# A change to a kernel

A Trainium2 kernel in Tile. Each change is traced through the code before it is run; then its result is given, and at the end why.

## The inputs

From the reference program:

~~~python
D_MODEL = 1024
BATCH = 1
SEQ = 512
DEPTH = 2
F_WIDTH = D_MODEL
F_GROUP_DIM = 128
F_GROUPS = F_WIDTH // F_GROUP_DIM
RET_HEADS = 4
RET_DK = D_MODEL // RET_HEADS
RET_DV = D_MODEL // RET_HEADS
RET_QK = RET_HEADS * RET_DK
RET_V = RET_HEADS * RET_DV
CHUNK = 128
ROPE_BASE = 10000.0
DECAY_OFFSET_FWD = 0.0
DECAY_OFFSET_BWD = 0.5
D_FF = 2816
CONV_WIDTH = 3
N_MOD = 6
EPS = 1e-6
IN_SIZES = (F_WIDTH, RET_QK, RET_QK, RET_V, RET_V, D_MODEL, D_MODEL)
D_IN = F_WIDTH + 2 * RET_QK + 2 * RET_V + 2 * D_MODEL
DEPTH_2 = 1
CTX_LEN = 256
GRID_W = 64
N_MOD_2 = 9
M_HEADS = 4
M_HD = 128
M_W = M_HEADS * M_HD
CONV_W = 3
POOL_WINDOWS = (2, 4, 8, 16)
POOL_GROUPS = len(POOL_WINDOWS)
POOL_W = 512
POOL_GW = POOL_W // POOL_GROUPS
MIX_W = M_W + POOL_W
M_COLS = 3 * M_W + 4 * M_HEADS
IN_COLS = M_COLS + POOL_W
_drawn_inputs = setup_inputs
def setup_inputs(seed=0):
    out = dict(first_inputs(seed))
    for name, value in second_inputs(seed + 1).items():
        if name != "x":
            out[name + "_2"] = value
    return out
def setup_inputs(seed=0):
    import zlib
    import numpy as np
    out = dict(_drawn_inputs(seed))
    spreads = {}
    factors = {'norm1_g': 6.387,
     'norm2_g': 5.009,
     'conv_b': 5.343,
     'conv_b_2': 3.691,
     'i_bias_2': 8.0,
     'head_norm_2': 4.978}
    for name, (base, spread) in spreads.items():
        noise = np.random.default_rng([zlib.crc32(name.encode()), seed]).standard_normal(out[name].shape)
        drawn = base * np.exp(spread * noise) if base else spread * noise
        out[name] = __import__('jax').numpy.asarray(drawn.astype(out[name].dtype))
    for name, factor in factors.items():
        out[name] = (out[name] * factor).astype(out[name].dtype)
    return out
~~~

## The kernel

This version passes the check below. Parts that the changes do not touch are left out, as marked.

~~~python
import math
from contextlib import ExitStack
import numpy as np
import concourse.bass as bass
import concourse.tile as tile
from concourse import mybir
from concourse._compat import with_exitstack
from concourse.masks import make_identity
F32 = mybir.dt.float32
F32R = mybir.dt.float32r
BF16 = mybir.dt.bfloat16
I32 = mybir.dt.int32
AF = mybir.ActivationFunctionType
ALU = mybir.AluOpType
PSUM = bass.MemoryType.PSUM
P = 128
D = 1024
KD = D // P
S = 512
DEPTH = 2
DFF = 2816
NPAIR = DFF // P
HEADS = 4
CTX = 256
T2 = CTX + S
EPS = 1e-6
# ... lines 27 to 29 left out
HALVES = [(0, 256), (256, 512)]
RGUESS = 1596981248.0
RA, RB, RC, RD = -3.957985960161154, 4.58417016965793, -0.8428823065236795, 1.486394837158597
LEAD = 0.3741598747514828
WMAX = 1056
COLS = [
# ... lines 36 to 40 left out
COFF = {}
# ... lines 42 to 45 left out
NCOLS = _o
@with_exitstack
def tile_two_blocks(ctx: ExitStack, tc: tile.TileContext, I, out):
    nc = tc.nc
    pe, act, dve, pool_e, sp = nc.tensor, nc.scalar, nc.vector, nc.gpsimd, nc.sync
    cst = ctx.enter_context(tc.tile_pool(name="cst", bufs=1))
    xp = ctx.enter_context(tc.tile_pool(name="xp", bufs=1))
    wp = ctx.enter_context(tc.tile_pool(name="wp", bufs=4))
    hp = ctx.enter_context(tc.tile_pool(name="hp", bufs=8))
    tp = ctx.enter_context(tc.tile_pool(name="tp", bufs=6))
    crs = ExitStack()
    crp = crs.enter_context(tc.tile_pool(name="crp", bufs=1, side="right"))
    pp = ctx.enter_context(tc.tile_pool(name="pp", bufs=6, space=PSUM))
    sp_ = ctx.enter_context(tc.tile_pool(name="spp", bufs=2, space=PSUM))
    dp = ctx.enter_context(tc.tile_pool(name="dp", bufs=1, space=bass.MemoryType.DRAM))
    uid = [0]
    def nm(s):
        uid[0] += 1
        return f"{s}_{uid[0]}"
    def T(n=S, tag="t", pool=None, dt=F32, p=P, bufs=None):
        t = (pool or tp).tile([p, n], dt, tag=tag, name=nm(tag), bufs=bufs)
        return t
    def PS(n=S, tag="mm"):
        pool = pp if tag == "mm" else sp_
        return pool.tile([P, 512], F32, tag=tag, name=nm(tag))[:, :n]
    def f(ap):
        return ap.bitcast(F32)
    ident = cst.tile([P, P], F32, name="ident")
    make_identity(nc, ident)
    identL = cst.tile([P, P], F32, name="identL")
    dve.tensor_scalar(identL, ident, LEAD, None, op0=ALU.mult)
    meanc = cst.tile([P, 3], F32, name="meanc")
# ... lines 78 to 80 left out
    zero = cst.tile([1, P], BF16, name="zero")
    dve.memset(zero, 0.0)
    def col(name, i):
        o = COFF[name] + i
        return cols[:, o:o + 1]
    bgq = []
    bgr = [0.0, 0.0]
    def wload(src, n, p=P, eng=None, per=1):
        raw = wp.tile([P, WMAX], F32, tag="raw", name=nm("raw"), bufs=4)
        sp.dma_start(raw[:p, :n] if per == 1 else raw[:p, :n].rearrange("p (m c) -> p m c", m=per), src)
        w = wsplit(raw[:p, :n], n, p, eng)
        bgr[0] += bgr[1]
        while bgr[0] >= 1.0:
            bgr[0] -= 1.0
            if bgq:
                bgq.pop(0)()
        return w
    def wsplit(raw, n, p=P, eng=None):
        hi = wp.tile([P, WMAX], F32R, tag="whi", name=nm("whi"))
        lo = wp.tile([P, WMAX], F32R, tag="wlo", name=nm("wlo"))
        act.activation(hi[:p, :n], raw, AF.Copy)
        (eng or dve).tensor_tensor(lo[:p, :n], raw, f(hi[:p, :n]), op=ALU.subtract)
        return hi[:p, :n], lo[:p, :n]
    def whold(src, n, slots):
        raw = wp.tile([P, WMAX], F32, tag="raw", name=nm("raw"), bufs=4)
        sp.dma_start(raw[:, :n], src)
        hi, lo = slots()
        act.activation(hi, raw[:, :n], AF.Copy)
        dve.tensor_tensor(lo, raw[:, :n], f(hi), op=ALU.subtract)
        return hi, lo
    def wk(w, k, width=P):
        return w[0][:, k * width:(k + 1) * width], w[1][:, k * width:(k + 1) * width]
    def split(src, hi, lo, eng=None):
        act.activation(hi, src, AF.Copy)
        (eng or dve).tensor_tensor(lo, src, f(hi), op=ALU.subtract)
    def mm(outs, ws, first=True, last=True, more=False):
        if more:
            first = False
        n = len(ws)
        for k, (wh, wl) in enumerate(ws):
            for ps, r in outs:
                pe.matmul(ps, lhsT=wh, rhs=r[k][0], start=first and k == 0, stop=False, skip_group_check=more)
                pe.matmul(ps, lhsT=wh, rhs=r[k][1], start=False, stop=False, skip_group_check=more)
            for ps, r in outs:
                pe.matmul(ps, lhsT=wl, rhs=r[k][0], start=False, stop=last and k == n - 1,
                          skip_group_check=more)
    def rsqrt_small(m, n, tag="sy"):
# ... lines 128 to 144 left out
    def mean_sq(parts, n):
        nt = n // P
        pm = PS(nt, "sm")
        pe.matmul(pm, lhsT=zero, rhs=zero[:, 0:nt], start=True, stop=False)
        for i, (sq, mc) in enumerate(parts):
            for t in range(nt):
                pe.matmul(pm[:, t:t + 1], lhsT=sq[:, t * P:(t + 1) * P], rhs=meanc[:, mc:mc + 1],
                          start=False, stop=i == len(parts) - 1 and t == nt - 1)
        return pm
    def bcast(y, n):
        pr = PS(n, "sm")
        for t in range(n // P):
            pe.matmul(pr[:, t * P:(t + 1) * P], lhsT=y[:, t:t + 1].to_broadcast([P, P]), rhs=identL,
                      start=True, stop=True)
        return pr
    def rstd_bcast(parts, n):
        return bcast(rsqrt_small(mean_sq(parts, n), n // P), n)
    def sumsq(tiles, n, scale=None, tail=2, na=1):
        both = T() if scale else T(S, "acc", bufs=1)
        parts = [both[:, i * n:(i + 1) * n] for i in range(na)]
        for k, t in enumerate(tiles):
# ... lines 166 to 181 left out
    def cut(tiles, c):
        return [t[:, c[0]:c[1]] for t in tiles]
    def hslots(n, tags=("hh", "hl"), pool=None):
        return [((pool or hp).tile([P, n], F32R, tag=tags[0], name=nm(tags[0]), bufs=8),
                 (pool or hp).tile([P, n], F32R, tag=tags[1], name=nm(tags[1]), bufs=8)) for _ in range(KD)]
    def scale_shift(tiles, R, G, SH, h, c):
        n = c[1] - c[0]
        for k, t in enumerate(tiles):
            hi, lo = h[k][0][:, c[0]:c[1]], h[k][1][:, c[0]:c[1]]
            tt = T()[:, :n]
            dve.scalar_tensor_tensor(tt, t, G(k), R, op0=ALU.mult, op1=ALU.mult)
            act.activation(hi, tt, AF.Identity, bias=SH(k))
            dve.scalar_tensor_tensor(lo, tt, SH(k), f(hi), op0=ALU.add, op1=ALU.subtract)
    def norm_part(tiles, c, G, SH, h, tail=1):
        xs = cut(tiles, c)
        R = rstd_bcast(sumsq(xs, c[1] - c[0], tail=tail), c[1] - c[0])
        scale_shift(xs, R, G, SH, h, c)
    def silu_row(src, pool):
        b = pool.tile([P, D], F32, tag="crow", name=nm("crow"))
        sg = wp.tile([P, WMAX], F32, tag="raw", name=nm("csig"), bufs=4)[:, :D]
        sp.dma_start(b, src.to_broadcast([P, D]))
        act.activation(sg, b, AF.Sigmoid)
        dve.tensor_tensor(b, b, sg, op=ALU.mult)
        return b
    def modcols(src, dsts, idx, raws=None):
        for n_, i in enumerate(idx):
            if raws:
                raw = raws[n_]
            else:
                raw = wp.tile([P, WMAX], F32, tag="raw", name=nm("ada"), bufs=4)
# ... lines 212 to 218 left out
    def drain_bg(rate):
        while bgq:
            bgq.pop(0)()
        bgr[1] = rate
    def mcols(r, c):
        return [(hi[:, c[0]:c[1]], lo[:, c[0]:c[1]]) for hi, lo in r]
    def mtiles(srcs, rhs, parts, ws=None, mid=None):
        ws = ws or [wload(s_, D) for s_ in srcs]
        pss = [PS() for _ in srcs]
        for c in parts:
            for w, ps in zip(ws, pss):
                mm([(ps[:, c[0]:c[1]], mcols(rhs, c))], [wk(w, k) for k in range(KD)])
                if mid and ps is pss[1]:
                    mid()
                    mid = None
        return pss
    def whole(hl, n):
        t = T()[:, :n]
        dve.tensor_tensor(t, f(hl[0]), f(hl[1]), op=ALU.add)
        return t
    def combos(B, slot, out_, ks, n, third=True):
        for k in ks:
            b11, b12 = whole(B[0][k], n), whole(B[1][k], n)
# ... lines 242 to 244 left out
            if third:
                dve.tensor_tensor(b12, b22, b12, op=ALU.subtract)
            t2 = T()[:, :n]
            dve.tensor_tensor(t2, b22, t1, op=ALU.subtract)
            b21 = whole(B[2][k], n)
            dve.tensor_tensor(b21, b21, t2, op=ALU.subtract)
            for i_, t in ((0, t1), (1, t2), (2, b12), (3, b21)):
                if third or i_ != 2:
                    out_[i_].append(slot())
                    split(t, *out_[i_][-1])
    def third(B, out_, n):
        for k in range(4):
            b12, b22 = whole(B[1][k], n), whole(B[3][k], n)
            dve.tensor_tensor(b22, b22, b12, op=ALU.subtract)
            out_[2].append(B[1][k])
            split(b22, *B[1][k])
    def quad_w(srcs):
        ra, rb = (wp.tile([P, WMAX], F32, tag="raw", name=nm("raw"), bufs=4)[:, :D] for _ in (0, 1))
# ... lines 263 to 266 left out
        A = wsplit(ra, D)
        dve.tensor_tensor(rb[:, 0:S], ra[:, 0:S], rb[:, 0:S], op=ALU.subtract)
        dve.tensor_tensor(ra[:, 0:S], w1, ra[:, 0:S], op=ALU.subtract)
        S12 = [wp.tile([P, WMAX], F32R, tag=t_, name=nm(t_)) for t_ in ("whi", "wlo")]
        for i, src in ((1, ra[:, 0:S]), (0, w1)):
            split(src, *(t_[:, i * S:(i + 1) * S] for t_ in S12))
        dve.tensor_tensor(ra[:, S:D], ra[:, S:D], ra[:, 0:S], op=ALU.subtract)
        S3A = wsplit(rb, D)
        S4 = wsplit(ra[:, S:D], S)
        return A, S12, S3A, S4
    def quad(w, B, tc_, n, mid=None):
        T1, T2, T3, T4 = tc_
        B11, _, B21, B22 = B
        A, S12, S3A, S4 = w
        def four(w, o_):
            return [wk(w, 4 * o_ + k) for k in range(4)]
        pa, pb, pc = PS(n), PS(n), PS(n)
        if 2 * n <= S:
            t, u2 = T(), T()[:, n:2 * n]
            s1, u3 = t[:, 0:n], t[:, n:2 * n]
        else:
            s1, u2, u3 = (T()[:, :n] for _ in range(3))
        mm([(pa, B11)], four(A, 0))
        act.activation(s1, pa, AF.Copy)
        mm([(pb, T2)], four(S12, 1))
        dve.tensor_tensor(u2, s1, pb, op=ALU.add)
        mm([(pc, T1)], four(S12, 0))
        mm([(pb, T3)], four(S3A, 0), more=True)
        dve.tensor_tensor(u3, s1, pb, op=ALU.add)
        dve.tensor_tensor(u3, u3, pc, op=ALU.add)
        mm([(pa, B21)], four(A, 1), more=True)
        mm([(pb, T4)], four(S3A, 1), more=True)
        if mid:
            mid()
        dve.tensor_tensor(s1, s1, pb, op=ALU.add)
        mm([(pc, B22)], four(S4, 0), more=True)
        dve.tensor_tensor(u2, u2, pc, op=ALU.add)
        return pa, u2, t if 2 * n <= S else s1, u3
    def head_ws(up, nh):
        return {(j, half): wload(up[half * NPAIR + j], D, eng=pool_e) for j in range(nh) for half in (0, 1)}
    def ffn(segs, up, down, groups, act_fn, sink, fp, bufs, heads, tails, hold=True,
            ws=None, start=None, before_tail=None, mid=None, defer=False, seven=None, ahead=2):
        order = []
        for j in range(NPAIR):
            order.append(("p", 0, j))
            for gi, (a, b) in enumerate(groups[:-1]):
                if min(b + ahead, NPAIR) - 1 == j:
                    order.append(("d", gi, 0))
        hid = {}
        nh, hparts = heads
        first = {}
        ws = ws or head_ws(up, nh)
        ws = {jh: [wk(w, k) for k in range(KD)] for jh, w in ws.items()}
        xs_ = ExitStack()
        xw = None
        for j, half in [(j, half) for j in range(nh) for half in (0, 1)]:
            if (j, half) not in ws:
                xw = xw or xs_.enter_context(tc.tile_pool(name=nm("dw"), bufs=1, side="right"))
                raw = wp.tile([P, WMAX], F32, tag="raw", name=nm("raw"), bufs=4)
                sp.dma_start(raw[:, :D], up[half * NPAIR + j])
                ws[j, half] = []
                for i in (0, 1):
                    hl = [xw.tile([P, S], F32R, name=nm("dw")) for _ in (0, 1)]
                    split(raw[:, i * S:(i + 1) * S], *hl, eng=pool_e)
                    ws[j, half] += [wk(hl, k) for k in range(4)]
        for si, c in hparts:
            for j in range(nh):
                for half in (0, 1):
                    if (j, half, si) not in first:
                        first[j, half, si] = PS(segs[si][0])
                    mm([(first[j, half, si][:, c[0]:c[1]], mcols(segs[si][1], c))],
                       ws[j, half])
                if mid:
                    mid()
# ... lines 341 to 345 left out
        def hid_slots(hl=None):
            hl = hl or [fp.tile([P, total], F32R, tag=t_, name=nm("dh"), bufs=bufs) for t_ in ("dh0", "dl0")]
            at = [sum(n for n, _ in segs[:si]) for si in range(len(segs))]
            return hl, [tuple(t[:, o:o + n] for t in hl) for o, (n, _) in zip(at, segs)]
        some = {}
        def down_w(m, a, b, eng=None):
            nb = (b - a) * P
            per = D // nb
            if per < 2:
                return wload(down[m][:, a * P:b * P], nb, eng=eng)
            if m % per == 0:
                some[a] = wload(down[m:m + per, :, a * P:b * P].rearrange("m p c -> p m c"), per * nb, eng=eng, per=per)
            o = m % per * nb
            return tuple(t[:, o:o + nb] for t in some[a])
        ready = {}
        def quad_prep(j):
            ready[j] = quad_w([up[j], up[NPAIR + j]])
        for at, (kind, gi, j) in enumerate(order):
            coming = None
            if seven and at + 1 < len(order) and order[at + 1][0] == "p" and order[at + 1][2] >= nh + 2:
                coming = lambda j=order[at + 1][2]: quad_prep(j)
            if kind == "p" and seven and nh <= j < nh + 2:
                seven["sums"](j - nh)
            if kind == "p" and seven and j == nh + 2 and "third" in seven:
# ... lines 370 to 401 left out
        held = []
        hs_ = ExitStack()
        if hold:
            tw = hs_.enter_context(tc.tile_pool(name=nm("tw"), bufs=8))
            held = [whold(down[m][:, a * P:b * P], nb,
                          lambda: [tw.tile([P, nb], F32R, tag=t_, name=nm(t_)) for t_ in ("twh", "twl")])
# ... lines 408 to 411 left out
        for ti, (si, c, after) in enumerate(tails):
            def tail_ws(m):
                return held[m] if hold else down_w(m, a, b, pool_e if si else dve)
            def tail_mm(m, w, ps, k0, k1):
                mm([(ps, mcols([hid[j][si] for j in range(a + k0, a + k1)], c))],
                   [wk(w, k) for k in range(k0, k1)], first=k0 == 0, last=k1 == b - a)
# ... lines 418 to 438 left out
    def x_tile(dt=F32):
        return xp.tile([P, KD * S], dt, tag="x", name=nm("xb"))
    def x_cols(t):
        return [t[:, k * S:(k + 1) * S] for k in range(KD)]
# ... lines 443 to 446 left out
    stp = sts.enter_context(tc.tile_pool(name="stp", bufs=6, side="right"))
    def ada_load(i):
        t = stp.tile([P, D], F32, tag="ada", name=nm("ada"))
        sp.dma_start(t, I["adaT"][0][i])
        return t
    ada = {i: ada_load(i) for i in (8, 0)}
    cols = cst.tile([P, NCOLS], F32, name="cols")
    sp.dma_start(cols, I["cols"])
    mods = []
    for l in range(DEPTH):
        raw = cst.tile([P, 48], F32, name=f"modr{l}")
        mod = cst.tile([P, 48], F32, name=f"mod{l}")
        g1 = cst.tile([P, 16], F32, name=f"gm{l}")
        mods.append((raw, mod, g1))
    def mod1(l, idx, raws=None):
        modcols(I["adaT"][l], [(crow, mods[l][0], 48)], idx, raws)
    def fin1(l, a, b):
        raw, mod, gm = mods[l]
        o = COFF["adab"] + l * 48
        dve.tensor_tensor(mod[:, a:b], raw[:, a:b], cols[:, o + a:o + b], op=ALU.add)
        for c0, gname, dst in ((8, "n1g", 0), (32, "n2g", 8)):
            if a <= c0 < b:
                go = COFF[gname] + l * 8
                dve.scalar_tensor_tensor(gm[:, dst:dst + 8], mod[:, c0:c0 + 8], 1.0,
                                         cols[:, go:go + 8], op0=ALU.add, op1=ALU.mult)
    def token_mix(l, h, after, before_tail, ws, mo, mp, mid=None):
        raw, mod, gm = mods[l]
        win = I["winT"][l]
        yr = []
        with tc.tile_pool(name=f"ret{l}", bufs=1) as rp:
            cosT = rp.tile([P, S], F32, name=nm("cosT"))
            sinT = rp.tile([P, S], F32, name=nm("sinT"))
            sp.dma_start(cosT, I["rope_c"])
            sp.dma_start(sinT, I["rope_s"])
            def qk_of(hd):
                srcs = [win[8 + 2 * hd], win[9 + 2 * hd], win[16 + 2 * hd], win[17 + 2 * hd]]
                if hd == 0 and l == 0:
                    return hq["qk0"]
                if hd == 0:
                    return mtiles(srcs, h, HALVES, ws, mid)
                return mtiles(srcs[:2], h, [(0, S)]) + mtiles(srcs[2:], h, [(0, S)])
            def yr_slot():
                return [mp.tile([P, S], F32R, tag=t_, name=nm(t_), bufs=8) for t_ in ("yrh", "yrl")]
            pend = []
            def rot(pss, nme):
                r = []
                for e in (0, 1):
                    m1, m2 = T(), T()
                    dve.tensor_tensor(m1, pss[0], cosT if e == 0 else sinT, op=ALU.mult)
                    dve.tensor_tensor(m2, pss[1], sinT if e == 0 else cosT, op=ALU.mult)
                    dve.tensor_tensor(m1, m1, m2, op=ALU.subtract if e == 0 else ALU.add)
                    hi = rp.tile([P, S], F32R, tag=f"{nme}h{e}", name=nm(nme))
                    lo = rp.tile([P, S], F32R, tag=f"{nme}l{e}", name=nm(nme))
                    split(m1, hi, lo)
                    r.append((hi, lo))
                return r
            def qk_rot(hd, qq=None):
                qk = qq + mtiles([win[16 + 2 * hd], win[17 + 2 * hd]], h, [(0, S)]) if qq else qk_of(hd)
                return rot(qk[:2], "q"), rot(qk[2:], "k")
            q, kk = qk_rot(0)
            for hd in range(HEADS):
                dm = rp.tile([P, 896], F32, tag="dm", name=nm("dm"))
# ... lines 509 to 511 left out
                for lt in range(4):
# ... lines 513 to 523 left out
                    hi = rp.tile([P, 256], F32R, tag="vh", name=nm("vh"), bufs=4)
                    lo = rp.tile([P, 256], F32R, tag="vl", name=nm("vl"), bufs=4)
# ... lines 526 to 531 left out
                def scores(lt):
                    ps = PS()
                    mm([(ps, q)], [(kk[e][0][:, lt * P:(lt + 1) * P], kk[e][1][:, lt * P:(lt + 1) * P])
                                   for e in (0, 1)])
                    t = T()
                    dve.tensor_tensor(t, ps, dm[:, 384 - P * lt:896 - P * lt], op=ALU.mult)
                    hi = rp.tile([P, S], F32R, tag="ph", name=nm("ph"), bufs=3)
                    lo = rp.tile([P, S], F32R, tag="pl", name=nm("pl"), bufs=3)
                    split(t, hi, lo)
                    return hi, lo
                def values(lt, pr):
                    for e in (0, 1):
                        mm([(py[e], [pr])], [(vt[lt][0][:, e * P:(e + 1) * P], vt[lt][1][:, e * P:(e + 1) * P])],
                           first=lt == 0, last=lt == 3)
                sg, prs = [], []
                for e in (0, 1):
# ... lines 548 to 554 left out
                    s_ = rp.tile([P, S], F32, tag=f"sg{e}", name=nm("sg"))
# ... lines 556 to 568 left out
                acc = rp.tile([P, S], F32, tag="acc", name=nm("acc"))
# ... lines 570 to 581 left out
                def norm_head(acc=acc, yg=yg):
                    R = rstd_bcast([(acc, 1)], S)
                    for e in (0, 1):
                        hi, lo = yr_slot()
                        dve.tensor_tensor(yg[e], yg[e], R, op=ALU.mult)
                        split(yg[e], hi, lo)
                        yr.append((hi, lo))
# ... lines 589 to 591 left out
        pq = mo.enter_context(tc.tile_pool(name=f"pq{l}", bufs=1))
        with tc.tile_pool(name=f"fou{l}", bufs=1) as fp:
            gt_ = fp.tile([P, 317], F32, name=nm("dftg"))
            sp.dma_start(gt_, I["dft_g"])
            tabs = []
            for n_ in ("dft_c", "dft_s"):
                raw = wp.tile([P, WMAX], F32, tag="raw", name=nm("raw"), bufs=4)
                sp.dma_start(raw[:, :516], I[n_])
                hi = fp.tile([P, 516], F32R, name=nm("tbh"))
                lo = fp.tile([P, 516], F32R, name=nm("tbl"))
                split(raw[:, :516], hi, lo)
                tabs.append((hi, lo))
            asp = [[fp.tile([P, 8, 2], F32R, name=nm("asp")) for _ in (0, 1)] for st in (0, 1)]
            first_s = fp.tile([P, 8, 2], F32, name=nm("firsts"))
            def seq(outs, src, tab):
                mm([(outs, [(tab[0][:, st * 258:(st + 1) * 258], tab[1][:, st * 258:(st + 1) * 258])
                            for st in (0, 1)])], src)
            def split_bias(ps, bias, p):
                hi = pq.tile([P, 258], F32R, name=nm("pqh"))
                lo = pq.tile([P, 258], F32R, name=nm("pql"))
                if bias is None:
                    split(ps, hi[:p], lo[:p])
                else:
                    act.activation(hi[:p], ps, AF.Identity, bias=bias)
                    dve.scalar_tensor_tensor(lo[:p], ps, bias, f(hi[:p]), op0=ALU.add, op1=ALU.subtract)
                return hi[:p], lo[:p]
            for half in (0, 1):
                uc = fp.tile([P, 4, 258], F32, tag="uc", name=nm("uc"))
                Ue, Uo = [], []
                for g in range(4):
# ... lines 622 to 625 left out
                    ue = fp.tile([P, 256], F32, tag="ue", name=nm("ue"), bufs=5)
                    uo = fp.tile([P, 256], F32, tag="uo", name=nm("uo"), bufs=5)
# ... lines 628 to 632 left out
                for st in (0, 1):
# ... lines 634 to 640 left out
                    for dst, c0 in ((Ac, 0), (As, 65)):
                        hi = fp.tile([P, 4, 63], F32R, tag="ah", name=nm("ah"), bufs=4)
                        lo = fp.tile([P, 4, 63], F32R, tag="al", name=nm("al"), bufs=4)
# ... lines 644 to 650 left out
                first = fp.tile([P, 2], F32, tag="first", name=nm("first"), bufs=2)
# ... lines 652 to 662 left out
            first = fp.tile([P, 2], F32, tag="first", name=nm("first"), bufs=2)
# ... lines 664 to 667 left out
        with tc.tile_pool(name=f"mrg{l}", bufs=1) as gp:
            mg = []
            for m in range(8):
                rw = wp.tile([P, WMAX], F32, tag="raw", name=nm("rwf"), bufs=4)
# ... lines 672 to 676 left out
                wfs = gp.tile([16, P], F32, tag="wfs", name=nm("wfs"), bufs=1)
                sp.dma_start(wfs, I["wfS"][l, m])
                wfsh = gp.tile([16, P], F32R, tag="wfsh", name=nm("wfsh"), bufs=1)
                wfsl = gp.tile([16, P], F32R, tag="wfsl", name=nm("wfsl"), bufs=1)
# ... lines 681 to 705 left out
                hi = gp.tile([P, S], F32R, name=nm("mgh"))
                lo = gp.tile([P, S], F32R, name=nm("mgl"))
                split(sa, hi, lo)
                mg.append((hi, lo))
            def out_part(m, w, k0, c):
                ps = PS(c[1] - c[0])
                mm([(ps, mcols(mg[k0:k0 + 4], c))], [wk(w, k) for k in range(4)])
                dve.scalar_tensor_tensor(x[m][:, c[0]:c[1]], ps, mod[:, 16 + m:17 + m],
                                         x[m][:, c[0]:c[1]], op0=ALU.mult, op1=ALU.add)
            for m in range(8):
                out_part(m, wload(I["woutT"][l, m][:, 0:512], 512), 0, (0, S))
            held = [whold(I["woutT"][l, m][:, 512:1024], 512,
                          lambda: [mp.tile([P, S], F32R, tag=t_, name=nm(t_), bufs=8) for t_ in ("yrh", "yrl")])
# ... lines 719 to 728 left out
    def conv(ps, wname, bname, wi, bi, n, taps):
        t = T()[:, :n]
        act.activation(t, ps, AF.Identity, bias=col(bname, bi), scale=col(wname, taps[1] + wi))
        dve.scalar_tensor_tensor(t[:, 1:n], ps[:, 0:n - 1], col(wname, taps[0] + wi), t[:, 1:n],
                                 op0=ALU.mult, op1=ALU.add)
        dve.scalar_tensor_tensor(t[:, 0:n - 1], ps[:, 1:n], col(wname, taps[2] + wi), t[:, 0:n - 1],
                                 op0=ALU.mult, op1=ALU.add)
        return t
    c2rows = []
    m2r = cst.tile([P, 2, 72], F32, name="m2r")
    m2 = cst.tile([P, 2, 72], F32, name="m2")
    G2 = cst.tile([P, 2, 24], F32, name="G2")
    Z2 = cst.tile([P, 2, 24], F32, name="Z2")
    def mod2(i):
        if not c2rows:
            c2rows.append(silu_row(I["c2"], crp))
        if i < 40 and len(c2rows) < 2:
            c2rows.append(silu_row(I["cc"], hq["pool"]))
        modcols(I["wmodT"], [(c2rows[0], m2r[:, 0, :], 72)] + ([(c2rows[1], m2r[:, 1, :], 40)] if i < 40 else []), [i])
    hq = {}
    def n1(l):
        raw, mod, gm = mods[l]
        hq["h"] = hslots(S)
        return lambda c: norm_part(x, c, lambda k: gm[:, k:k + 1], lambda k: mod[:, k:k + 1], hq["h"])
    def n2(l):
        raw, mod, gm = mods[l]
        hq["h"] = hslots(S)
        return lambda c: norm_part(x, c, lambda k: gm[:, 8 + k:9 + k], lambda k: mod[:, 24 + k:25 + k], hq["h"])
# ... lines 757 to 773 left out
    fgG = cst.tile([P, 8], F32, name="fgG")
# ... lines 775 to 795 left out
    def start0(mp):
        raw, mod, gm = mods[0]
# ... lines 798 to 805 left out
        R = rstd_bcast([(acc, 0)], S)
# ... lines 807 to 809 left out
        def first_w(m):
            w = wload(win[m], D, eng=pool_e if m % 2 else dve)
            wks.append([wk(w, k) for k in range(KD)])
        def held_w(m):
            rw = wp.tile([P, WMAX], F32, tag="raw", name=nm("raw"), bufs=4)
            sp.dma_start(rw[:, :D], win[m])
            ks = []
            for j in (0, 1):
                hi, lo = (mp.tile([P, S], F32R, tag=t_, name=nm(t_), bufs=8) for t_ in ("yrh", "yrl"))
                split(rw[:, j * S:(j + 1) * S], hi, lo)
                ks += [wk((hi, lo), k) for k in range(4)]
            wks.append(ks)
# ... lines 822 to 856 left out
    for l in range(DEPTH):
        raw, mod, gm = mods[l]
        mo = ExitStack()
        mp = mo.enter_context(tc.tile_pool(name=f"mix{l}", bufs=1))
# ... lines 861 to 875 left out
        def after_mix(c):
            if nxt[0] is None:
                nxt[0] = n2(l)
            nxt[0](c)
        nextw = {}
        def before_mix_tail():
            drain_bg(0.0)
            nextw["ffn"] = head_ws(I["upT"][l], 2)
        mid = token_mix(l, h, after_mix, before_mix_tail, hq.get("ws"), mo, mp, mid)
        h = hq["h"]
        def start_ffn():
            if l == 0:
                for i in range(48):
                    bgq.append(lambda i=i: mod1(1, [i]))
                bgq.append(lambda: fin1(1, 0, 48))
            else:
                for i in range(40):
                    bgq.append(lambda i=i: mod2(i))
            bgr[1] = 0.8 if l == 0 else 0.68
        def before_ffn_tail():
            drain_bg(0.0)
            if l == 0:
                hq["ws"] = [wload(I["winT"][1][m], D) for m in (8, 9, 16, 17)]
            else:
                hq["ws"] = head_ws(I["up2T"][0], 2)
        def geglu(pa, pb, j, n):
            taps = [l * 132 + i * 44 for i in range(3)]
            a = conv(pa, "convw", "convb", j, l * 44 + j, n, taps)
            b = conv(pb, "convw", "convb", 22 + j, l * 44 + 22 + j, n, taps)
            act.activation(a, a, AF.Gelu)
            dve.tensor_tensor(a, a, b, op=ALU.mult)
            return a
        def sink1(si, m, ps, c, first):
            dve.scalar_tensor_tensor(x[m][:, c[0]:c[1]], ps, mod[:, 40 + m:41 + m], x[m][:, c[0]:c[1]],
                                     op0=ALU.mult, op1=ALU.add)
        nx = [None]
        def after_ffn(c, l=l, nx=nx):
            if l == 0:
                if nx[0] is None:
                    nx[0] = n1(1)
                nx[0](c)
            else:
                between(c)
        hd_ = (3, [(0, c) for c in HALVES])
        with tc.tile_pool(name=f"ffn{l}", bufs=1) as fp:
# ... lines 921 to 924 left out
    def pre(tiles, c, w_, j, h):
        norm_part(tiles, c, lambda k: G2[:, w_, 8 * j + k:8 * j + k + 1],
                  lambda k: m2[:, w_, 24 * j + k:24 * j + k + 1], h)
    def post(tiles, zt, c, w_, j, tail=2, on_dve=()):
        n = c[1] - c[0]
        zs, xs = cut(zt, c), cut(tiles, c)
        R = rstd_bcast(sumsq(zs, n, tail=tail), n)
        for k in range(KD):
            dve.scalar_tensor_tensor(zs[k], zs[k], Z2[:, w_, 8 * j + k:8 * j + k + 1], R,
                                     op0=ALU.mult, op1=ALU.mult)
            (dve if k in on_dve else pool_e).tensor_tensor(xs[k], xs[k], zs[k], op=ALU.add)
    def swiglu(pa, pb, j, n):
        s_ = T()[:, :n]
        act.activation(s_, pa, AF.Sigmoid)
        dve.tensor_tensor(s_, s_, pa, op=ALU.mult)
        dve.tensor_tensor(s_, s_, pb, op=ALU.mult)
        return s_
    def swiglu_quad(pa, c12, c21, c22, hl):
        n = hl[0].shape[1] // 2
        one = 2 * n <= S
# ... lines 945 to 955 left out
    def sink2(zs):
        def go(si, m, ps, c, first):
            zz = zs[si][m][:, c[0]:c[1]]
            if first:
                act.activation(zz, ps, AF.Copy)
            else:
                dve.tensor_tensor(zz, zz, ps, op=ALU.add)
        return go
    CC = (0, CTX)
    crs.close()
    cps = ExitStack()
    cp = cps.enter_context(tc.tile_pool(name="ctxp", bufs=1, side="right"))
    xcs = ExitStack()
    xcp = xcs.enter_context(tc.tile_pool(name="xcp", bufs=1, side="right"))
    def xc_tile(dt=F32):
        return xcp.tile([P, KD * CTX], dt, tag="xc", name=nm("xcb"))
    def xc_load(t):
        for k in range(KD):
            sp.dma_start(t[:, k * CTX:(k + 1) * CTX], I["ctxT"][:, k * CTX:(k + 1) * CTX])
        return [t[:, k * CTX:(k + 1) * CTX] for k in range(KD)]
# ... lines 976 to 979 left out
    xd = dp.tile([P, KD * S], F32, name="xd")
    def mid2(rest=mid):
        rest()
        pre(xc, CC, 1, 0, hc)
        for k in range(KD):
            for i_ in (0, 1):
                act.activation(hr[k][i_][:, 0:S - N3], f(h[k][i_][:, N3:S]), AF.Copy)
        for xs, r1, n in later:
            R1 = bcast(r1, n)
            for k in range(KD):
                dve.scalar_tensor_tensor(xs[k], xs[k], col("fing", k), R1, op0=ALU.mult, op1=ALU.mult)
        for k in range(KD):
            sp.dma_start(xd[:, k * S:(k + 1) * S], x[k])
# ... lines 993 to 996 left out
    zcp = zcs.enter_context(tc.tile_pool(name="zcp", bufs=1, side="right"))
    z = [zcp.tile([P, S], F32, name=nm("z")) for k in range(KD)]
    zc = [zcp.tile([P, CTX], F32, name=nm("zc")) for k in range(KD)]
    with tc.tile_pool(name="ffa", bufs=1) as fp:
        def lat_end(c):
            if hn2[0] is None:
                hn2[0] = hslots(S)
            post(x, z, c, 0, 0)
            pre(x, c, 0, 1, hn2[0])
        def ctx_end(c):
            post(xc, zc, c, 1, 0)
        qs = ExitStack()
        qp = qs.enter_context(tc.tile_pool(name="qp", bufs=1, side="right"))
        tz = qp.tile([P, 9 * N3], F32R, name=nm("tc"))
        places = []
        def slot():
            if not places:
                for t, n in ((xc_tile(F32R), KD * CTX), (x_tile(F32R), KD * S), (tz, 9 * N3)):
                    places.extend(t[:, o:o + N3] for o in range(0, n - N3 + 1, N3))
            return places.pop(), places.pop()
        Ts = [[], [], [], []]
        B = [mcols(h[0:4], (0, N3)), hr[0:4], mcols(h[4:8], (0, N3)), hr[4:8]]
        def sums(i):
            combos(B, slot, Ts, (2 * i, 2 * i + 1), N3, third=False)
        def reload():
            x[:] = x_cols(x_tile())
            for k in range(KD):
                sp.dma_start(x[k], xd[:, k * S:(k + 1) * S])
            xc[:] = xc_load(xc_tile())
# ... lines 1026 to 1035 left out
    with tc.tile_pool(name="ml", bufs=1) as mp, tc.tile_pool(name="ml2", bufs=1) as mp2:
        rows = mp.tile([36, 2], F32, name="rowc")
        sp.dma_start(rows, I["rowc"])
        dmk = mp.tile([P, 2, P], F32, name="dmk")
        sp.dma_start(dmk, I["dmk2"])
        wq = mp.tile([P, 4, P], F32, name="wq")
        wkk = mp.tile([P, 4, P], F32, name="wkk")
        sp.dma_start(wq, I["wq"])
        sp.dma_start(wkk, I["wk"])
        va = [mp.tile([P, 4, 130], F32, name=f"va{t}") for t in range(6)]
        gt = mp.tile([P, 6, 2, 36], F32, name="gt")
# ... lines 1047 to 1049 left out
        aT = mp.tile([P, 6, 36], F32, name="aT")
        eT = mp.tile([P, 4, 36], F32, name="eT")
        Mh = mp.tile([36, S], F32R, name="Mh")
        Ml = mp.tile([36, S], F32R, name="Ml")
        idr = mp.tile([36, 36], F32R, name="idr")
        act.activation(idr, ident[:36, :36], AF.Copy)
        so = [mp2.tile([P, S], F32, name=nm("so")) for _ in range(4)]
        us = [mp2.tile([P, T2], F32, name=nm("us")) for _ in range(4)]
        mixp = [None] * 8
        def mix_slot(m):
            mixp[m] = (hp.tile([P, S], F32R, tag="hh", name=nm("mxh"), bufs=8),
                       hp.tile([P, S], F32R, tag="hl", name=nm("mxl"), bufs=8))
            return mixp[m]
        def lhs(t, k):
            if t < 2:
                return tuple(a[:, t * P:(t + 1) * P] for a in hc[k])
            return tuple(a[:, (t - 2) * P:(t - 1) * P] for a in h[k])
        def values2(t, half, wv):
            ps = PS(264)
            for k in range(KD):
# ... lines 1070 to 1083 left out
        def pool_out(g):
            ps = PS()
            pe.matmul(ps, lhsT=wpl[:, g, :], rhs=pools[g], start=True, stop=True)
            t = T()
            act.activation(t, ps, AF.Identity, scale=col("pscale", g))
            split(t, *mix_slot(4 + g))
# ... lines 1090 to 1096 left out
        for half in (1, 0):
# ... lines 1098 to 1100 left out
        gp = pls.enter_context(tc.tile_pool(name="poolp", bufs=1))
        wpl = gp.tile([P, 4, P], F32, name="wpl")
        sp.dma_start(wpl, I["wpool"])
        pools = []
        for g, win in enumerate((2, 4, 8, 16)):
# ... lines 1106 to 1108 left out
            u = gp.tile([P, S], F32, tag="pu", name=nm("pu"), bufs=4)
# ... lines 1110 to 1113 left out
            a = gp.tile([P, 8, 80], F32, tag="pa", name=nm("pa"))
            pool_e.memset(a, 0.0)
            pool_e.tensor_copy(a[:, :, lo:lo + 64], u.rearrange("p (r c) -> p r c", r=8))
            b = gp.tile([P, 24, 64], F32, tag="pb", name=nm("pb"))
# ... lines 1118 to 1145 left out
        act.activation(gc, gc, AF.Exp, scale=-1.0)
# ... lines 1147 to 1152 left out
        act.activation(gb, gb, AF.Exp, scale=-1.0)
        def natural(dst, src):
            dve.tensor_copy(dst[0:32], src[0:32])
            for a, b in segs:
                dve.tensor_copy(dst[32:36, a:b], src[32:36, a:b][:, ::-1])
        for o_, ps in zip(so, mtiles([I["win2T"][4 + m] for m in range(4)], h, [(0, S)])):
# ... lines 1159 to 1162 left out
        natural(ga, gb)
        def by_token(src, dst, t0, nt):
            pt = PS(36 * nt, "sm")
            for t in range(nt):
                pe.matmul(pt[:, t * 36:(t + 1) * 36], lhsT=src[:, (t0 + t) * P:(t0 + t + 1) * P],
                          rhs=ident[:36, :36], start=True, stop=True)
            dve.tensor_copy(dst.rearrange("p t r -> p (t r)"), pt)
# ... lines 1170 to 1185 left out
        zx = mp2.tile([P, S], F32, name="zx")
        with tc.tile_pool(name="hd", bufs=1) as gp:
            def ex_tiles(hd):
                if hd % 2:
                    return [gp.tile([P, S], F32, tag="ex", name=nm("ex"), bufs=12) for _ in range(12)]
                both = [wp.tile([P, WMAX], F32R, tag=t_, name=nm("exw")) for _ in range(3) for t_ in ("whi", "wlo")]
                return [f(b_[:, j * S:(j + 1) * S]) for b_ in both for j in (0, 1)]
            def head_in(hd):
                q = gp.tile([P, S], F32, tag="q", name=nm("q"), bufs=2)
                kt = gp.tile([P, T2], F32, tag="k", name=nm("k"), bufs=2)
# ... lines 1196 to 1217 left out
                for i in range(6):
                    for d in (0, 1):
# ... lines 1220 to 1225 left out
                        else:
                            j = i - 2
                            act.activation(e[:, j * P:(j + 1) * P], md[:, j * P:(j + 1) * P], AF.Exp,
                                           bias=bias, scale=-1.0)
                            a, b = ((j + 1) * P, S) if d == 0 else (0, j * P)
                            if b > a:
                                act.activation(e[:, a:b], pm[:, a:b], AF.Exp, bias=bias, scale=-1.0)
                        ex[d].append(e)
                    ps = PS()
                    pe.matmul(ps, lhsT=kt[:, i * P:(i + 1) * P], rhs=q, start=True, stop=True)
                    for d in (0, 1):
                        if i < 2:
# ... lines 1238 to 1244 left out
            def head_sum(hd, ex):
                hn = gp.tile([P, 4, P], F32, tag="hn", name=nm("hn"), bufs=2)
                ss = T(8, "ss", bufs=2)[:, 0:4]
                for t in range(4):
# ... lines 1249 to 1256 left out
                    pv = po.rearrange("p (d c) -> p d c", d=2)
                    act.activation(dn2, pv[:, :, 128], AF.Copy)
                    dve.scalar_tensor_tensor(dn, dn2, -1.0, dn2, op0=ALU.mult, op1=ALU.max)
                    dve.tensor_tensor(dn, dn, eT[:, t, hd::32], op=ALU.max)
# ... lines 1261 to 1272 left out
            def head_out(hd, hn):
                pt = PS()
                for t in range(4):
                    pe.matmul(pt[:, t * P:(t + 1) * P], lhsT=hn[:, t, :], rhs=identL, start=True, stop=True)
                t_ = T()
                dve.scalar_tensor_tensor(t_, pt, col("hnorm", hd), so[hd], op0=ALU.mult, op1=ALU.mult)
                split(t_, *mix_slot(hd))
            ex = head_in(0)
            for hd in range(HEADS):
                hn = head_sum(hd, ex)
                if hd + 1 < HEADS:
                    ex = head_in(hd + 1)
                    head_out(hd, hn)
            z = [t_[:, 0:S] for t_ in us] + so[0:3] + [zx]
            sk = sink2([z])
            def out_part(m, w, k0, c):
                ps = PS(c[1] - c[0])
                mm([(ps, mcols(mixp[k0:k0 + 4], c))], [wk(w, k) for k in range(4)])
                sk(0, m, ps, c, k0 == 4)
            for m in range(KD):
                out_part(m, wload(I["wout2T"][m][:, 512:1024], 512), 4, (0, S))
                if m == 2:
                    head_out(3, hn)
        with tc.tile_pool(name="wo", bufs=1) as gp:
            held = [whold(I["wout2T"][m][:, 0:512], 512,
                          lambda: [gp.tile([P, S], F32R, tag=t_, name=nm(t_), bufs=8) for t_ in ("woh", "wol")])
                    for m in range(KD)]
            headw = head_ws(I["up2T"][1], 2)
            hlast = [(hp.tile([P, S], F32R, tag="hh", name=nm("hh"), bufs=8),
                      hp.tile([P, S], F32R, tag="hl", name=nm("hl"), bufs=8)) for _ in range(4)] + mixp[0:4]
            def out_end(c):
                post(x, z, c, 0, 1)
                pre(x, c, 0, 2, hlast)
            for m in range(KD):
                out_part(m, held[m], 0, HALVES[0])
            for m in range(KD):
                if m == 4:
                    out_end(HALVES[0])
                out_part(m, held[m], 0, HALVES[1])
            out_end(HALVES[1])
    zp = ctx.enter_context(tc.tile_pool(name="zp", bufs=1))
    z = [zp.tile([P, S], F32, name=nm("z")) for k in range(KD)]
    def finish(c):
        post(x, z, c, 0, 2, on_dve=(1, 3, 5, 7) if c[0] else ())
        for k in range(KD):
            (sp if k % 2 else act).dma_start(out[:, k * S + c[0]:k * S + c[1]], x[k][:, c[0]:c[1]])
    with tc.tile_pool(name="ffb", bufs=1) as fp:
        qs = ExitStack()
        qps = []
        def slot2():
            if not qps:
                qps.append(qs.enter_context(tc.tile_pool(name="qq", bufs=1, side="right")))
            return [qps[0].tile([P, 256], F32R, name=nm("tc")) for _ in (0, 1)]
        Ts2 = [[], [], [], []]
        B2 = [mcols(hlast[4 * i:4 * i + 4], c) for i in (0, 1) for c in HALVES]
        ffn([(S, hlast)], I["up2T"][1], I["down2T"][1], GROUPS3, swiglu, sink2([z]), fp, 8,
            (3, [(0, c) for c in HALVES]), [(0, c, finish) for c in HALVES], ws=headw,
            seven={"sums": lambda i: combos(B2, slot2, Ts2, (2 * i, 2 * i + 1), 256), "B": B2, "T": Ts2, "n": 256,
                   "fn": swiglu_quad, "end": qs.close})
def _consts():
# ... lines 1333 to 1354 left out
    c["dmask"] = dm
    p_, t_ = np.arange(P)[:, None], np.arange(P)[None, :]
    c["dmk2"] = np.stack([np.where(p_ > t_, 1e30, 0.0), np.where(p_ < t_, 1e30, 0.0)], 1)
    rc = np.zeros((4, P, 8, 64))
    for g, win in enumerate((2, 4, 8, 16)):
        lo, hi = win // 2, win - 1 - win // 2
        def cnt(n):
            t = np.arange(n)
            return np.minimum(t + hi, n - 1) - np.maximum(t - lo, 0) + 1.0
# ... lines 1364 to 1366 left out
def _mt(w):
    K, M = w.shape
    return w.reshape(K // P, P, M // P, P).transpose(2, 1, 0, 3).reshape(M // P, P, K)
def _colp(v):
    return v.reshape(-1, P).T
# ... lines 1372 to 1418 left out
def kernel(**inputs):
# ... lines 1420 to 1424 left out
    for name, a in arrays.items():
        aps[name] = nc.dram_tensor(name, a.shape, mybir.dt.from_np(a.dtype), kind="ExternalInput").ap()
    out = nc.dram_tensor("out", (P, KD * S), F32, kind="ExternalOutput").ap()
# ... lines 1428 to 1433 left out
~~~

## The check

Each version is built for the chip and then run in the instruction-level simulator with its race detector on. The run must end, and the outputs must be finite and agree with the reference within bounds. A version can fail by a data race, a semaphore race, a deadlock, NaN or inf, wrong values, a read of memory that it has not written, or a refusal by the build. The simulator fills memory that was never written with NaN and refuses most reads of bytes that still belong to an earlier tile. Tile gives a tile its slot at its first write; tiles of one tag take their slots in the order in which the code first writes them, while other ready work may be reordered; a deadlock over slots is found when the kernel is built. The race detector takes semaphore waits and drains, with what follows from them, as order. Queue order serves between TensorE's matmuls and transposes, except in the row-tile case below; on another engine it does not order a compute instruction's write after an earlier compute instruction's read, whatever the distance. It also counts as data races, when nothing orders them, two engines on one PSUM bank and 32-partition quadrant, reads included; two matmuls from different row tiles of one tiling mode into one bank and quadrant; and two Pool instructions in which different Q7 cores both read or both write the same 16 partitions, the cores being counted from each operand's start partition. A wait on an engine's compute instruction covers its earlier compute instructions. Most reads of SBUF or PSUM bytes last written under another tensor's name are refused, padding included.

## Change 1, to the kernel above

~~~diff
--- before.py
+++ after.py
@@ -1285,30 +1285,36 @@
                     head_out(hd, hn)
             z = [t_[:, 0:S] for t_ in us] + so[0:3] + [zx]
             sk = sink2([z])
-            def out_part(m, w, k0, c):
+            def out_part(m, w, k0, c, w4=None):
                 ps = PS(c[1] - c[0])
-                mm([(ps, mcols(mixp[k0:k0 + 4], c))], [wk(w, k) for k in range(4)])
-                sk(0, m, ps, c, k0 == 4)
+                ks = list(range(k0, k0 + 4)) + ([4, 5, 6, 7] if w4 else [])
+                mm([(ps, mcols([mixp[k] for k in ks], c))],
+                   [wk(w, k) for k in range(4)] + ([wk(w4, k) for k in range(4)] if w4 else []))
+                sk(0, m, ps, c, k0 == 4 or w4 is not None)
+            wtwo = {}
+            def last_four(m):
+                if m % 2 == 0:
+                    wtwo[0] = wload(I["wout2T"][m:m + 2, :, 512:1024].rearrange("m p c -> p m c"), D, per=2)
+                return tuple(t_[:, m % 2 * S:m % 2 * S + S] for t_ in wtwo[0])
             for m in range(KD):
-                out_part(m, wload(I["wout2T"][m][:, 512:1024], 512), 4, (0, S))
-                if m == 2:
+                out_part(m, last_four(m), 4, HALVES[0])
+                if m == 3:
                     head_out(3, hn)
         with tc.tile_pool(name="wo", bufs=1) as gp:
             held = [whold(I["wout2T"][m][:, 0:512], 512,
                           lambda: [gp.tile([P, S], F32R, tag=t_, name=nm(t_), bufs=8) for t_ in ("woh", "wol")])
                     for m in range(KD)]
             headw = head_ws(I["up2T"][1], 2)
-            hlast = [(hp.tile([P, S], F32R, tag="hh", name=nm("hh"), bufs=8),
-                      hp.tile([P, S], F32R, tag="hl", name=nm("hl"), bufs=8)) for _ in range(4)] + mixp[0:4]
+            hlast = mixp
             def out_end(c):
                 post(x, z, c, 0, 1)
                 pre(x, c, 0, 2, hlast)
             for m in range(KD):
                 out_part(m, held[m], 0, HALVES[0])
             for m in range(KD):
-                if m == 4:
+                if m == 2:
                     out_end(HALVES[0])
-                out_part(m, held[m], 0, HALVES[1])
+                out_part(m, held[m], 0, HALVES[1], last_four(m))
             out_end(HALVES[1])
     zp = ctx.enter_context(tc.tile_pool(name="zp", bufs=1))
     z = [zp.tile([P, S], F32, name=nm("z")) for k in range(KD)]
~~~

### Trace

1. The hunk, item by item.
   - `out_part` gains `w4=None`. The K list becomes `ks`, with blocks 4..7 added when `w4` is given, and the `first` argument of `sk` becomes `k0 == 4 or w4 is not None`. It touches PSUM tag `mm`, `mixp`, `z`.
   - `wtwo` and `last_four(m)` are new: one `wload` per two m, `per=2`, n = 1024. They touch the `wp` tags `raw`, `whi`, `wlo`.
   - The first m loop now covers `HALVES[0]` only, and `head_out(3, hn)` moves from m == 2 to m == 3.
   - `hlast = mixp` replaces four new `hh`/`hl` pairs plus `mixp[0:4]`.
   - `out_end(HALVES[0])` moves from m == 4 to m == 2.
   - The last loop passes `last_four(m)` as `w4`. These `wload` calls stand after `headw = head_ws(I["up2T"][1], 2)`.

2. Arithmetic of `out_part`. In the first loop k0 = 4 and `w4` is None, so ks = 4..7, four weight blocks, and `sk(..., True)` copies into `z[m][:, 0:256]`. Next comes `out_part(m, held[m], 0, HALVES[0])` with ks = 0..3, and `sk(..., False)` adds. In the last loop ks = 0..7, weights `held[m]` blocks 0..3 then `w4` blocks 0..3, and `sk(..., True)` copies into columns 256:512. Both halves sum eight K blocks exactly once. In `mm`, n = 8, start falls at k == 0 and stop at k == 7. The sum is right.

3. Is the paired load indexed correctly? For m = 0 the source is `wout2T[0:2, :, 512:1024]` seen as p m c, and the target is `raw[:p, :1024]` seen as p (m c) with m = 2. `last_four(1)` returns columns 512:1024, which is the second m. The last trip, m = 7, gives 7 % 2 * 512 = 512 of the load made at m = 6. 1024 fits in `WMAX` = 1056. `down_w` slices its tiles in the same style. Closed by `m % 2 * S:m % 2 * S + S`.

4. Does `hlast = mixp` overwrite values still needed? `out_end(HALVES[0])` runs at m == 2 and `pre` writes columns 0:256 through `scale_shift`, which slices `h[k][0][:, c[0]:c[1]]`. Columns 0:256 of `mixp[4:8]` were read in the first loop and those of `mixp[0:4]` in the middle loop, both earlier in the code. The remaining `out_part` calls read 256:512 only, and `out_end(HALVES[1])` comes after them all. The reads of 0:256 precede the writes, and Tile tracks write-after-read dependencies on the same tile. No hazard in the values.

5. Moving `head_out(3, hn)`: it reads `so[3]` and writes `mixp[3]`. `z` holds `us`, `so[0:3]` and `zx`, so `so[3]` is not overwritten. The first reader of `mixp[3]` is the middle loop, after the move. It closes there.

6. Slots of `hh` and `hl`: eight each. The eight `mixp` pairs were allocated with these tags before and stay live as `hlast`. No new tile is asked for, so demand falls. Closed.

7. Slots of `whi` and `wlo`. `wp = ... tile_pool(name="wp", bufs=4)`, and `wsplit` makes `wp.tile([P, WMAX], F32R, tag="whi", ...)` and the same for `wlo`, with no `bufs` override. So there are four slots of each tag. Each `wload` takes one of each.

   The first loop makes four `wload` calls (m = 0, 2, 4, 6). Each tile is freed after its two m trips, none of which needs anything later than itself, so these pass.

   `held` uses `whold` with tags `woh` and `wol` from its own pool and only borrows `raw`. It takes no `whi` slot.

   `headw`: `head_ws(up, nh)` with nh = 2 runs `wload` for j = 0, 1 and half = 0, 1, which is four calls. These occupy all four `whi` and all four `wlo` slots.

   The last loop at m = 0: `last_four(0)` calls `wload`, which asks for a fifth `whi`. Which tile can release a slot?

8. Who reads `headw`? It is passed as `ws=headw` to the last `ffn`, whose printed lines map it to `ws[j, half]` blocks. They are then used in `for si, c in hparts: ... mm([(first[j, half, si]..., mcols(segs[si][1], c))], ws[j, half])`. Here hparts is `[(0, c) for c in HALVES]` and segs is `[(S, hlast)]`. So each of the four weight tiles is read for columns 0:256 of `hlast` and again for columns 256:512. A tile is released only after all its accessors, so no `headw` tile is freed before a matmul on `hlast[:, 256:512]`.

9. What does `hlast[:, 256:512]` wait for? It is written by `out_end(HALVES[1])`. That calls `post(x, z, HALVES[1], 0, 1)`, whose `sumsq(zs, ...)` takes all eight `z[k][:, 256:512]`, and then `pre`. Those `z` columns are written by `sk` in the last loop, including m = 0, whose accumulation uses `w4 = last_four(0)` blocks. Those blocks are the fifth `whi`/`wlo` pair.

   The chain is: fifth `whi` slot → release of a `headw` tile → matmul on `hlast` half 1 → `pre` half 1 → `z` half 1 → `out_part(0, held[0], 0, HALVES[1], last_four(0))` → fifth `whi`. It closes on itself.

10. Could the order of first writes avoid it? Tiles of one tag are first written in code order. `headw` stands before the last loop, so its four `whi` tiles take their slots before `last_four(0)`. Reordering other ready work does not swap them. Could an earlier `whi` tile still hold a spare? There are four slots in all and four live `headw` tiles, so no. Before the change, nothing between `headw` and `ffn` took a `whi`: the last loop used only `held[m]`. That is why the old code could hold four head weights there. The omitted parts of `ffn` can add readers of `headw` but cannot remove the half-1 matmul printed above.

11. The remaining places. `raw` has four slots, each freed after its split. The fifth raw's split stalls on the missing slot, which is a result of the same cycle. PSUM: `PS(256)` still takes one `mm` tile per `out_part`, no more than before. The new operands are F32R weights from `wsplit`, the same kind as the old ones. No further fault.

12. Weighing: values, columns and PSUM groups hold, and the reuse of `mixp` is ordered. The one fault is the slot cycle of steps 7 to 10. It exists on every schedule, because it depends only on four slots, four `headw` tiles, the code order of first writes and the data chain of step 9. It is found when the kernel is built, before anything runs. The expected result is a deadlock over the `whi`/`wlo` slots.

Verdict before the run: it deadlocks (chance of passing: 3 in 100).

### Result

The version deadlocked.

~~~text
DeadlockException: Deadlock detected!
Tile whi_4477_23419 (needed by I-23421, InstActivation from kernel.py::101) is waiting for a slot of tag 'whi' of pool 'wp' (bufs=4); all of that tag's slots are held by whi_4457_23283, whi_4460_23289, whi_4463_23295, whi_4466_23301.
Tile raw_4577_23935 (needed by I-23936, InstDMACopy from kernel.py::326) is waiting for a slot of tag 'raw' of pool 'wp' (bufs=4); all of that tag's slots are held by raw_4476_23417, raw_4517_23608, raw_4522_23666, raw_4527_23724.
Tile mm_4530_23730 (needed by I-23731, InstMatmult from kernel.py::122) is waiting for a slot of tag 'mm' of pool 'pp' (bufs=6); all of that tag's slots are held by mm_4479_23423, mm_4480_23449, mm_4520_23614, mm_4521_23640, mm_4525_23672, mm_4526_23698.
If the tiles on a line above must be live at the same time, raise bufs= for their tag or give some of them another tag.
  line 1434, in kernel: with tile.TileContext(nc) as tc:
~~~

## Trying a fix

Steps 7 to 10 found this cycle. whi_4477 is the `whi` tile of `last_four(0)` in the last loop; the four holders, whi_4457 to whi_4466, are `headw`. The stalled `raw` and `mm` tiles follow from it. `headw` must be first written after the last loop's loads.

~~~diff
--- before.py
+++ after.py
@@ -1305,5 +1305,4 @@
                           lambda: [gp.tile([P, S], F32R, tag=t_, name=nm(t_), bufs=8) for t_ in ("woh", "wol")])
                     for m in range(KD)]
-            headw = head_ws(I["up2T"][1], 2)
             hlast = mixp
             def out_end(c):
@@ -1316,4 +1315,5 @@
                     out_end(HALVES[0])
                 out_part(m, held[m], 0, HALVES[1], last_four(m))
+            headw = head_ws(I["up2T"][1], 2)
             out_end(HALVES[1])
     zp = ctx.enter_context(tc.tile_pool(name="zp", bufs=1))
~~~

The last loop's four weight pairs now take `whi` and `wlo` slots first, and each is freed after two `out_part` calls that need no head weight. The four `headw` pairs then take those slots before `out_end(HALVES[1])`, which asks for none. No tile or byte is added. The remaining risk is a fault in the untested reuse of `mixp` or in left-out lines; steps 4 to 6 hold, so passing is likely. Chance of passing: 89 in 100.

The patched version passed the check.

The pass confirms that the slot cycle is gone and that no second fault was hidden behind it; the patched version was not run on a chip. The "must" above is too strong: it would also break the cycle to leave one slot of `whi` and one of `wlo` free for the last loop, for example with only three head pairs placed before it, or to give the head weights a tag of their own where space allows; neither was tried. The patch cures the fault and keeps every other part of the change. It gives up loading the head weights ahead of the last loop. That `out_end(HALVES[1])` "asks for none" rests partly on left-out lines of `sumsq` and `rsqrt_small`; the run agrees with it.

## Why change 1 failed

The deciding rule, that tiles of one tag are first written in code order, comes from the statement of the check. Before the change `headw` stood in the same place and did no harm, because the last loop used only `held[m]`, whose split weights take `woh` and `wol` from their own pool.

On a chip. The build stops while the instructions are being ordered, so no program exists and nothing reaches a chip.

The trace in hindsight. Steps 7 to 9 decided it, and step 10 fixed the order; they hold. Step 9 leaned on `sumsq`, which is partly left out, but the printed loop in `post` that adds `zs[k]` to `xs[k]` carries the chain alone. Step 11 foresaw the stalled split; it did not follow the stall into `mm`, where six waiting tiles fill the pool as a consequence. The failing run left the values of steps 2 to 5 untested, since nothing ran; the patched version keeps those lines and passed, which bears them out.

To carry over. When a loop gains a load from a tag that prefetched weights already fill, count the tag's slots at that point in code order, and check whether any reader of the prefetched tiles depends on that loop's results.
